# A change to a kernel

A Trainium2 kernel in raw Bass. Each change is traced through the code before it is run; then its result is given, and at the end why.

## The inputs

From the reference program:

~~~python
D_MODEL = 1024
BATCH = 1
SEQ = 512
DEPTH = 1
DEC_BATCH = 8
DEC_SEQ = 8
PAST_LEN = 2048
PAGE_SIZE = 128
SW_HEADS = 8
SW_KV_HEADS = 2
SW_GROUP = SW_HEADS // SW_KV_HEADS
SW_HEAD_DIM = 64
WINDOW = 128
SW_BLOCK = 128
HG_HEADS = 4
HG_KEY_DIM = 128
HG_VAL_DIM = 128
HG_CHUNK = 64
MEM_LEN = 256
MX_HEADS = 4
MX_HEAD_DIM = 128
SW_Q = SW_HEADS * SW_HEAD_DIM
SW_KV = SW_KV_HEADS * SW_HEAD_DIM
HG_K = HG_HEADS * HG_KEY_DIM
HG_V = HG_HEADS * HG_VAL_DIM
MX_W = MX_HEADS * MX_HEAD_DIM
N_BRANCH = 3
IN_SIZES = (SW_Q, SW_KV, SW_KV, HG_K, HG_K, HG_V, HG_V, MX_W, N_BRANCH * D_MODEL)
IN_WIDTH = sum(IN_SIZES)
IN_OFFSETS = tuple(int(o) for o in np.cumsum(IN_SIZES)[:-1])
D_FF = ((8 * D_MODEL + 3 * 256 - 1) // (3 * 256)) * 256
ALPHA = (2.0 * DEPTH) ** 0.25
BETA = (8.0 * DEPTH) ** -0.25
LN_EPS = 1e-5
RMS_EPS = 1e-6
kernel_name = 'hybrid_swa_sink_hgrn2_memory_decode_step'
~~~

The reference program's inputs, by name, type and shape:

~~~text
x_prompt: float32 [1, 512, 1024]
x_sample: float32 [8, 8, 1024]
cache_k_win: float32 [1, 8, 128, 2, 64]
cache_v_win: float32 [1, 8, 128, 2, 64]
state_hgrn: float32 [1, 8, 4, 128, 128]
cache_mem_k: float32 [1, 8, 256, 4, 128]
cache_mem_v: float32 [1, 8, 256, 4, 128]
mem_prompt: float32 [1, 256, 1024]
ln0_w: float32 [1024]
ln0_b: float32 [1024]
w_in: float32 [1, 1024, 6400]
w_up_sw: float32 [1, 512, 1024]
w_up_hg: float32 [1, 512, 1024]
w_up_mx: float32 [1, 512, 1024]
sw_sinks: float32 [1, 8]
hg_lower_bound: float32 [2, 512]
hg_norm_w: float32 [1, 128]
w_mem_kv: float32 [1, 1024, 1024]
w_o: float32 [1, 1024, 1024]
ln1_w: float32 [1, 1024]
ln1_b: float32 [1, 1024]
w_ffn_in: float32 [1, 1024, 5632]
w_ffn_out: float32 [1, 2816, 1024]
ln2_w: float32 [1, 1024]
ln2_b: float32 [1, 1024]
~~~

## The kernel

This version passes the check below. Parts that the changes do not touch are left out, as marked.

~~~python
from contextlib import ExitStack
import numpy as np
import concourse.bass as bass
from concourse import mybir
F32 = mybir.dt.float32
F32R = mybir.dt.float32r
BF16 = mybir.dt.bfloat16
ALU = mybir.AluOpType
ACT = mybir.ActivationFunctionType
AX = mybir.AxisListType
P = 128
D = 1024
KT = D // P
SEQ, NB, NS = 512, 8, 8
T = SEQ + NB * NS
TH = T // 2
WIN, MEM = 128, 256
NBLK = SEQ // P
# ... lines 19 to 28 left out
def shape_constants():
# ... lines 30 to 49 left out
    own8 = (np.arange(P)[:, None] // NS == np.arange(NB)[None, :]).astype(np.float32)
    return {
        "c_negd": negd, "c_negs": negs, "c_masks": masks,
# ... lines 53 to 66 stand in the diff
    def unit(name, k0, nk, c0, nc_):
        units.append((name, k0, nk, c0, nc_))
        return len(units) - 1
    def full(kind, idx, name, c0):
        u = unit(name, 0, KT, c0, P)
        for half in range(2):
            outs[kind, idx, half] = [(u, k, k) for k in range(KT)]
    order = []
    def plan(keys):
        order.extend(keys)
    for idx in range(8):
# ... lines 78 to 81 left out
    for kind, c0 in (("mq", C_MQ), ("hq", C_HQ), ("hf", C_HF), ("hi", C_HI), ("hg", C_HG)):
        proj += [(kind, h, c0 + h * P) for h in range(4)]
    for kind, idx, c0 in proj:
        full(kind, idx, "sq" if kind == "sq" else "w_in", idx if kind == "sq" else c0)
        plan([(kind, idx, 0), (kind, idx, 1)])
    for br in range(3):
        for c in range(0, KT, 2):
            for cc in (c, c + 1):
                full(f"gate{br}", cc, "w_in", C_GATE + GATE_OF[br] * D + cc * P)
                plan([(f"gate{br}", cc, 0), (f"gate{br}", cc, 1)])
            u = unit(f"up{br}", 0, 4, c * P, 2 * P)
            for cc in (c, c + 1):
# ... lines 94 to 113 stand in the diff
        parts = []
        for k0 in range(0, FT_, 8):
            nk = min(8, FT_ - k0)
            u = unit("ffn_out", k0, nk, c * P, P)
            parts += [(u, k, k0 + k) for k in range(nk)]
        outs["y", c, half] = parts
        plan([("y", c, half)])
# ... lines 121 to 172 stand in the diff
            out((kind, j, 1))
            if kind in ("sk", "sv"):
                steps.append(("turn", kind, j))
    steps.append(("wk",))
    state["side"], state["pos"] = att, 0
    for kind in ("mq", "hq", "hf", "hi", "hg"):
        for j in range(4):
# ... lines 180 to 182 left out
            if kind == "hi":
                steps.append(("turn", kind, j))
    while state["pos"] < len(att) + 2:
# ... lines 186 to 198 stand in the diff
                        steps.append(("rms_sum", after))
                    if after == 3:
                        steps += [("rms", h) for h in range(4)]
# ... lines 202 to 239 stand in the diff
for _s in SCHEDULE:
    if _s[0] == "out" and _s[1] in ("o", "y"):
        Y_NO[1 + (_s[1] == "y"), _s[3], _s[2]] = len(Y_NO) + 1
OUT_CHUNKS = {0: [(0, 128), (128, 128), (256, 32)], 1: [(288, 128), (416, 96), (512, 64)]}
def build_decoder_layer(nc, a, outs_):
    ctx = ExitStack()
    with ctx:
        place = {"at": 16512}
        def sb(name, shape, dt, offset=None):
            size = int(np.prod(shape[1:])) * mybir.dt.size(dt)
            if offset is None:
                offset = place["at"]
                place["at"] += -(-size // 32) * 32
            return nc.alloc_sbuf_tensor_at(name, list(shape), dt, offset=offset)
        def sem(name):
# ... lines 255 to 263 stand in the diff
        SMALL = sb("small", [P, 9], F32)
        SINK = sb("sinks8", [P, 9], F32)
# ... lines 266 to 275 left out
        SG = [sb(f"gate{i}", [P, TH], F32) for i in range(4)]
        FT = [sb(f"to_turn{i}", [P, T], F32, sg0 + 4 * T * i) for i in range(2)]
# ... lines 278 to 288 left out
        MKTM = sb("mem_k_tokens", [P, 2, 512], F32, o)
        proj0 = place["at"]
        SQ = sb("sq", [P, 4, T], F32)
        MQ = sb("mq", [P, 4, T], F32)
        HQ = sb("hq", [P, 4, T], F32)
        HB = sb("hb", [P, 4, T], F32)
        HK = sb("hk", [P, 4, T], F32)
        HV = sb("hv", [P, NBLK + 1, 512], F32)
        HG = sb("hg", [P, 4, T], F32)
        skv = place["at"]
        SK = sb("sk", [P, T], F32)
        SV = sb("sv", [P, NBLK + 1, P], F32)
        mkv = place["at"]
        MKT = sb("mem_kT", [P, 4, MEM], F32)
        MV = sb("mem_v", [P, 2, 512], F32)
# ... lines 304 to 308 left out
        XS = [sb(f"x_tokens{i}", [P, D], F32, arena + 4096 * i if i < 3 else hv0 + 4096 * (i - 3))
              for i in range(5)]
        hg0 = hv0 + (NBLK + 1) * 512 * 4
# ... lines 312 to 322 stand in the diff
        RRS = sb("rms_rstd", [P, 8, TH], F32, hs)
        RSQ = sb("rms_squares", [P, 2, TH], F32, hs + 8 * TH * 4)
        MASKS = sb("masks", [P, 8, P], F32)
        RST = sb("reset", [P, T], BF16)
        STATE = sb("state", [P, 4, P], F32)
# ... lines 328 to 333 left out
        SIN = sb("sample_state", [P, NB, P], F32, mkv)
# ... lines 335 to 342 left out
        Y = sb("pre_norm", [P, KT, T], F32, o); o += KT * T * 4
        SQR = sb("squares", [P, KT, TH], F32, o); o += KT * TH * 4
# ... lines 345 to 351 stand in the diff
        silu_tanh, gate_used, ex_free = sem("silu_tanh"), sem("gate_used"), [sem(f"ex_free{i}") for i in range(2)]
        ident_in, vec_in, sink_in, attc_in, mask_in = (
            sem(n) for n in ("ident_in", "vec_in", "sink_in", "attc_in", "mask_in"))
        memx_in = [sem(f"memx_in{i}") for i in range(2)]
        xs_in = [sem(f"xs_in{i}") for i in range(5)]
        vecT_ready, setup_done, lb_shifted, lb_exp = (
            sem(n) for n in ("vecT_ready", "setup_done", "lb_shifted", "lb_exp"))
        x_var, x_rstd, x_scaled, xT_ready, x_lo_done = (
            sem(n) for n in ("x_var", "x_rstd", "x_scaled", "xT_ready", "x_lo_done"))
        memT_ready, mem_hi_done, turn_ready = sem("memT_ready"), sem("mem_hi_done"), sem("turn_ready")
        f_ready, logf_done = sem("f_ready"), sem("logf_done")
        cache_in, cacheT_ready, sample_q = sem("cache_in"), sem("cacheT_ready"), sem("sample_q")
        ring_in = [sem(f"ring_in{i}") for i in range(4)]
        ring_used, memK_turned, mkb_used, qm_ready = (
            sem(n) for n in ("ring_used", "memK_turned", "mkb_used", "qm_ready"))
        scores_ready, max_ready, p_exp, p_ready, pT_ready, pv_ready = (
            sem(n) for n in ("scores_ready", "max_ready", "p_exp", "p_ready", "pT_ready", "pv_ready"))
        d_ready, e_ready, ekq_ready, a_ready, a_sum, kT_ready, ho_ready = (
            sem(n) for n in ("d_ready", "e_ready", "ekq_ready", "a_ready", "a_sum", "kT_ready", "ho_ready"))
        state_in, vb_ready, state_out, kv_stored = (
            sem(n) for n in ("state_in", "vb_ready", "state_out", "kv_stored"))
        rms_sq, rms_sum, rms_rstd, branch_split = (
            sem(n) for n in ("rms_sq", "rms_sum", "rms_rstd", "branch_split"))
        mix_split, y_ready, mean_ready, centered, squared, var_ready, ln_rstd = (
            sem(n) for n in ("mix_split", "y_ready", "mean_ready", "centered", "squared", "var_ready", "ln_rstd"))
        hidden_done, ln_scaled, ln_hi, ln_lo, outT_ready = (
            sem(n) for n in ("hidden_done", "ln_scaled", "ln_hi", "ln_lo", "outT_ready"))
        out_dma = [sem(f"out_dma{i}") for i in range(2)]
        cache_moved, prompt_state_out = sem("cache_moved"), sem("prompt_state_out")
# ... lines 381 to 387 left out
        hg_no = {u: i for i, u in enumerate(hg_units)}
        first_use, last_use = {}, {}
        for key in ORDER:
# ... lines 391 to 395 left out
        def unit_used(eng, u):
            if u in inner_no:
                eng.wait_ge(w_used, inner_no[u])
            else:
                eng.wait_ge(out_ready, OUT_NO[last_use[u][0]] + 1)
# ... lines 401 to 423 left out
            return ap.unsqueeze(1).to_broadcast([ap.shape[0], n, ap.shape[1]])
        def f32(ap):
# ... lines 426 to 432 stand in the diff
                        (raw[:, :, 64:128], w[:, :, (c0 + 4) * 64:(c0 + 4) * 64 + 64])]
            if name == "up0":
                w = a["w_up_sw"].rearrange("(g k p) n -> g p k n", g=2, p=64)
                v = raw[:, :, :].rearrange("p (k c) n -> p k (c n)", k=4)
                return [(v[64 * g:64 * g + 64], w[g, :, :, c0:c0 + ncols]) for g in range(2)]
            src = {"mem": "w_mem_kv", "w_in": "w_in", "up1": "w_up_mx", "up2": "w_up_hg", "w_o": "w_o",
                   "ffn_in": "w_ffn_in", "ffn_out": "w_ffn_out"}[name]
            w = a[src].rearrange("(k p) n -> p k n", p=P)[:, k0:k0 + nk, c0:c0 + ncols]
# ... lines 441 to 450 stand in the diff
            return (P * n, P, LEVELS) if n < NBLK else (SEQ, NB * NS, SAMPLE_LEVELS)
        def lo_of(u):
            return P if u[:2] == ("w", 0) else 0
        def keys_free(eng, b):
            eng.wait_ge(memK_turned, b + 1)
            if b >= 2:
                last = b - 2
                if last % 4 < 3:
                    eng.wait_ge(mkb_used, 3 * (last // 4) + last % 4 + 1)
                else:
                    eng.wait_ge(scores_ready, att_no["ms", last // 4] + 1)
# ... lines 462 to 473 left out
        def _(pe):
            uses = [0] * 8
            def take(bank, *what):
                if uses[bank]:
                    pe.wait_ge(bank_free[bank], uses[bank])
                uses[bank] += 1
                if what:
                    bank_use[what] = (bank, uses[bank])
# ... lines 482 to 488 stand in the diff
                bank = take(main_bank(key))
                if kind == "mem":
                    saved(pe, "memx", 1, 0)
# ... lines 492 to 502 left out
                for i, (u, tile, k) in enumerate(parts):
                    if first_use[u] == (key, i):
# ... lines 505 to 511 stand in the diff
                    if last_use[u] == (key, i) and u in inner_no:
                        mm.then_inc(w_used, 1)
                mm.then_inc(out_ready, 1)
            def main_pair(c):
                keys = ("y", c, 0), ("y", c, 1)
# ... lines 517 to 519 left out
                for unit in dict.fromkeys(u for u, _, _ in parts):
                    pe.wait_ge(w_hi, unit + 1)
                    pe.wait_ge(w_lo, unit + 1)
                    for half in range(2):
                        bank = banks[half]
                        for i, (u, tile, k) in enumerate(parts):
# ... lines 526 to 532 stand in the diff
                            if last_use[u] == (keys[half], i) and u in inner_no:
                                mm.then_inc(w_used, 1)
                        if unit == parts[-1][0]:
# ... lines 536 to 542 left out
            def turn_keys(b):
                keys = ring_tile()
# ... lines 545 to 552 left out
            def scores(u):
                kind, no = u[0], att_no[u]
                if kind == "w":
                    n, g = u[1:]
                    lo = lo_of(u)
# ... lines 558 to 564 left out
                elif kind == "ws":
# ... lines 566 to 570 left out
                    for kv in range(2):
                        for b in range(NB):
                            r, c = b // 2, 2 * (b % 2) + kv
                            dst = banks[r // 2][32 * c:32 * c + 32, 192 * (r % 2):192 * (r % 2) + 192]
# ... lines 575 to 623 left out
            def values(u):
# ... lines 625 to 637 left out
                elif kind == "ws":
                    for kv in range(2):
                        for b in range(NB):
                            r, c = b // 2, 2 * (b % 2) + kv
                            dst = bank[64 * kv:64 * kv + 64, 32 * b:32 * b + 32]
# ... lines 643 to 664 left out
            def hgrn_pairs(u):
# ... lines 666 to 669 left out
                nl = len(levels)
                pe.wait_ge(ekq_ready, no + 1)
# ... lines 672 to 679 left out
            def hgrn_out(u):
# ... lines 681 to 684 left out
                pe.wait_ge(a_sum, no + 1)
                saved(pe, "kT", no)
                if n < NBLK:
# ... lines 688 to 694 stand in the diff
                    mm = pe.matmul(sbank[:, 0:P], KTM[no % 2][:], v, start=True, stop=True)
                else:
# ... lines 697 to 703 stand in the diff
                    for i in range(2):
                        sbank = take(T0_ + i, "state", no, i)
                        mm = pe.matmul(sbank[:, :], KTM[no % 2][0:w, :], VB[:, 4 * i:4 * i + 4, :],
                                       start=True, stop=True)
                mm.then_inc(ho_ready, 1)
            for s in SCHEDULE:
# ... lines 710 to 712 left out
                elif what == "setup":
                    pe.wait_ge(vec_in, 128)
                    pe.transpose(take(V_, "vec")[:, 0:57], VR[0:57, :], IDENT[0:57, 0:57]).then_inc(vecT_ready, 1)
# ... lines 716 to 737 left out
                elif what == "turn_mem":
                    idx = rest[0]
                    out_saved(pe, ("mem", idx, 0))
                    src = MKT[:, idx, :] if idx < 4 else FT[0][:, 0:MEM]
# ... lines 742 to 745 left out
                elif what == "turn":
# ... lines 747 to 750 left out
                    src = SK if kind == "sk" else FT[idx % 2]
                    for t, (t0, n) in enumerate(TOKENS):
                        if kind == "sk" and t < NBLK - 1:
                            continue
                        dst = b0[0:n, P * t:P * t + P] if t < NBLK else b1[0:n, 0:P]
                        mm = pe.transpose(dst, src[:, t0:t0 + n], IDENT[:])
                    mm.then_inc(turn_ready, 1)
                elif what == "wk":
                    pe.wait_ge(cache_in, 32)
                    for i in range(2):
                        bank = take(T0_ + i, "cacheT", i)
# ... lines 762 to 768 stand in the diff
                elif what == "C":
                    (hgrn_out if rest[0] == "h" else values)(rest)
                elif what == "rms_sum":
                    h = rest[0]
                    for half in range(2):
                        pe.wait_ge(rms_sq, 2 * h + half + 1)
                        bank = take(V_, "rms", h, half)
# ... lines 776 to 788 stand in the diff
                    bank = take(T0_, "var", ln, half)
                    for c in range(KT):
                        pe.wait_ge(squared, 16 * (ln - 1) + 8 * half + c + 1)
# ... lines 792 to 803 left out
        def _(sp):
            sp.dma_start(IDENT[:], a["c_ident"]).then_inc(ident_in, 16)
# ... lines 806 to 815 stand in the diff
                    saved(sp, "outT", i, 0)
                    saved(sp, "outT", i, 1)
                    dst = outs_["y_p"][t0:t0 + n, :] if t0 < SEQ else outs_["y_s"]
                    sp.dma_start(dst, OUTT[i % 2][0:n, :]).then_inc(out_dma[i % 2], 16)
                    i += 1
            for s in out_dma:
                sp.wait_ge(s, 48)
        @block.gpsimd
        def _(pool):
            def load(sem_, dst, src):
                pool.dma_start(dst, src).then_inc(sem_, 16)
# ... lines 827 to 839 left out
            def load_ring(i):
# ... lines 841 to 846 left out
                src = a["mem_k_s"] if i < 8 else a["mem_v_s"]
# ... lines 848 to 894 left out
        def _(act):
            steps = [0]
# ... lines 897 to 912 left out
            def copy(dst, src):
                return act.activation(dst, src, ACT.Copy)
# ... lines 915 to 943 left out
            def softmax_exp(u):
# ... lines 945 to 952 left out
                lo, w = lo_of(u), {"ws": 192}.get(kind, 256)
# ... lines 954 to 960 left out
                else:
                    for s in range(4 if kind == "mp" else 1):
                        src = BANK[S0_ + s // 2][:, 256 * (s % 2):256 * (s % 2) + 256]
# ... lines 964 to 967 left out
            def save_probs_T(u):
# ... lines 969 to 978 left out
                else:
                    c0 = lo_of(u) // P
                    for i in range(2):
                        src = BANK[T0_ + i][:, :].rearrange("p (a c t) -> p a c t", a=2, c=2)
# ... lines 983 to 1001 left out
            def hgrn_decays(u):
# ... lines 1003 to 1005 left out
                nl = len(levels)
# ... lines 1007 to 1021 left out
            def save_decayed_keys(u):
                no = hg_no[u]
                w = hg_cols(u[1])[1]
# ... lines 1025 to 1040 stand in the diff
                    copy(VEC[:, 0:57], BANK[V_][:, 0:57]).then_inc(bank_free[V_], 1)
                    saved(act, "vec")
                    act.wait_ge(lb_shifted, 1)
                    act.activation(LBT[:, 0:8], LBT[:, 0:8], ACT.Exp).then_inc(lb_exp, 1)
                elif what == "memx":
                    t = rest[0]
                    act.wait_ge(memT_ready, t + 1)
# ... lines 1048 to 1054 stand in the diff
                elif what == "rstd0":
                    act.wait_ge(x_var, 1)
# ... lines 1057 to 1070 left out
                elif what == "turn_mem":
# ... lines 1072 to 1074 left out
                    dst = (MKTM if idx < 4 else MV)[:, :, P * (idx % 4):P * (idx % 4) + P]
                    copy(dst, BANK[V_][:, 0:MEM].rearrange("p (c n) -> p c n", c=2)).then_inc(bank_free[V_], 1)
                elif what == "turn":
# ... lines 1078 to 1081 left out
                    if kind == "sk":
                        copy(SKTM[:, 0, :], b0[:, 384:512]).then_inc(bank_free[T0_], 1)
                        copy(SKTM[0:64, 1, :], b1[0:64, 0:P]).then_inc(bank_free[T1_], 1)
                    else:
                        full = SV[:, 0:4, :] if kind == "sv" else HV[:, 0:4, P * idx:P * idx + P]
                        tail = SV[0:64, 4, :] if kind == "sv" else HV[0:64, 4, P * idx:P * idx + P]
# ... lines 1088 to 1127 left out
                elif what == "center":
                    ln, half = rest
# ... lines 1130 to 1138 left out
                elif what == "var":
                    ln, half = rest
# ... lines 1141 to 1162 left out
        def _(dve):
# ... lines 1164 to 1170 left out
            def main(key):
# ... lines 1172 to 1194 left out
                elif kind[:2] == "up":
# ... lines 1196 to 1199 left out
                    dst = mix if kind == "up0" else gate
# ... lines 1201 to 1207 left out
                elif kind == "fu":
                    dve.wait_ge(out_ready, OUT_NO[key] + 1)
                    gate = SG[2 * (idx % 2) + half][:]
# ... lines 1211 to 1228 left out
            def softmax_max(u):
# ... lines 1230 to 1240 left out
                if kind[0] == "w":
                    lo, w = lo_of(u), {"ws": 192}.get(kind, 256)
                    for s in range(4):
                        kv, jj = s // 2, s % 2
                        if kind == "w":
                            bias, slope = NEGD[:, lo:w], 8.0 * 2.0 ** -(2 * u[2] + jj + 4 * kv + 1)
                            src = BANK[S0_ + kv][:, 256 * jj + lo:256 * jj + 256]
                        else:
                            bias, slope = NEGS[:, s, :], SMALL[:, 0:1]
                            src = BANK[S0_ + kv][:, 192 * jj:192 * jj + 192]
                        ins = dve.scalar_tensor_tensor(out=x[:, s, lo:w], in0=bias, scalar=slope, in1=src,
# ... lines 1252 to 1260 left out
                    dve.tensor_scalar(st[:, 4:8], st[:, 0:4], -0.125, None, ALU.mult).then_inc(max_ready, 1)
                else:
                    nbank = 2 if kind == "mp" else 1
                    for i in range(nbank):
                        src = BANK[S0_ + i][:, :].rearrange("p (s k) -> p s k", s=2)[:, 0:nbank]
# ... lines 1266 to 1270 left out
            def softmax_divide(u):
# ... lines 1272 to 1274 left out
                lo, w = lo_of(u), {"ws": 192}.get(kind, 256)
# ... lines 1276 to 1285 left out
                dve.tensor_tensor(x, x, bcast(st[:, 24:24 + ns], w - lo), ALU.mult).then_inc(p_ready, 1)
            window_units = [u for u in att_units if u[0][0] == "w"]
            n_window_exps = {u: i + 1 for i, u in enumerate(window_units)}
            def hgrn_distances(u):
                _, n, h = u
                t0, w, levels = hg_cols(n)
                e = E[hg_no[u] % 2]
                b = HB[:, h, t0:t0 + w]
                for i, m in enumerate(levels):
                    v = level_view(b, m)
                    dve.tensor_tensor(level_view(e[:, i, 0:w], m), v,
                                      v[:, :, m - 1:m].to_broadcast([P, w // (2 * m), 2 * m]), ALU.subtract)
                c = w if n < NBLK else NS
# ... lines 1299 to 1301 left out
            def hgrn_decayed(u):
# ... lines 1303 to 1305 left out
                nl = len(levels)
# ... lines 1307 to 1317 left out
                if n < NBLK:
                    dve.tensor_tensor(EK[:, :, :], e[:, :, :], over(k, 8), ALU.mult)
                else:
                    dve.tensor_tensor(EK[:, 0:nl, 0:w], e[:, 0:nl, 0:w], over(k, nl), ALU.mult)
                    dve.tensor_tensor(EK[:, 7, 0:w], e[:, 7, 0:w], k, ALU.mult)
                dve.tensor_tensor(QW[no % 2][:, 0:w], QE[:, 0:w], q, ALU.mult)
                dve.tensor_tensor(EQ[:, 0:nl, 0:w], e[:, 0:nl, 0:w], over(q, nl), ALU.mult).then_inc(ekq_ready, 1)
            def hgrn_mask(u):
                _, n, h = u
                no = hg_no[u]
                _, w, levels = hg_cols(n)
                nl = len(levels)
                dve.wait_ge(a_ready, no + 1)
                if n < NBLK:
                    for i in range(2):
                        src = BANK[S0_ + i][:, :].rearrange("p (l t) -> p l t", l=4)
                        dve.tensor_tensor(AM[:, 4 * i:4 * i + 4, :], src, MASKS[:, 4 * i:4 * i + 4, :], ALU.mult)\
                            .then_inc(bank_free[S0_ + i], 1)
                        saved(dve, "a", no, i)
                else:
                    src = BANK[S0_][:, :].rearrange("p (l t) -> p l t", l=4)
# ... lines 1339 to 1341 left out
                    if h:
# ... lines 1343 to 1351 stand in the diff
                no = hg_no[u]
                dve.wait_ge(ho_ready, no + 1)
                if n == 0:
                    dve.tensor_copy(STATE[:, h, :], BANK[T1_][:, 0:P]).then_inc(bank_free[T1_], 1)
# ... lines 1356 to 1359 left out
                else:
# ... lines 1361 to 1363 left out
                    for i in range(2):
                        o = SOUT[:, 4 * i:4 * i + 4, :]
                        dve.tensor_tensor(o, o, BANK[T0_ + i][:, :].rearrange("p (b e) -> p b e", b=4), ALU.add)\
                            .then_inc(bank_free[T0_ + i], 1)
# ... lines 1368 to 1380 stand in the diff
                    dve.memset(EPS[:, 0:1], LN_EPS)
                    dve.memset(EPS[:, 1:2], RMS_EPS)
# ... lines 1383 to 1416 left out
                elif what == "scale0":
# ... lines 1418 to 1420 left out
                    dve.tensor_scalar(x, x, BNV[0:TOKENS[t][1], t, 0:1], BNR[0:TOKENS[t][1], t:t + 1],
                                      ALU.subtract, ALU.mult).then_inc(x_scaled, 1)
                elif what == "ln0":
# ... lines 1424 to 1430 left out
                    if t == NBLK:
                        dve.wait_ge(attc_in, 48)
                elif what == "scan":
# ... lines 1434 to 1440 stand in the diff
                elif what == "A" and rest[0] != "h":
                    softmax_max(rest)
                elif what == "N":
# ... lines 1444 to 1446 left out
                elif what == "rms_sum":
# ... lines 1448 to 1454 left out
                    for half in range(2):
                        o = HQ[:, h, half * TH:half * TH + TH]
                        dve.tensor_tensor(RSQ[:, half, :], o, o, ALU.mult).then_inc(rms_sq, 1)
# ... lines 1458 to 1466 left out
                elif what == "branch":
                    br, j = rest
# ... lines 1469 to 1473 left out
                    src = (SQ, MQ, HQ)[br][:, j, :]
# ... lines 1475 to 1484 left out
                elif what == "center":
                    ln, half = rest
                    mb = MEAN_BANK[half]
# ... lines 1488 to 1492 left out
                elif what == "norm":
                    ln, half = rest
# ... lines 1495 to 1517 left out
def kernel(x_prompt, x_sample, cache_k_win, cache_v_win, state_hgrn, cache_mem_k, cache_mem_v, mem_prompt,
# ... lines 1519 to 1549 left out
    arrays, ins, outs = {}, {}, {}
    for name, value in data.items():
        value = np.ascontiguousarray(value)
        arrays[f"in_{name}"] = value
        ins[name] = nc.dram_tensor(f"in_{name}", value.shape, mybir.dt.from_np(value.dtype),
                                   kind="ExternalInput").ap()
    for name, shape in shapes.items():
        outs[name] = nc.dram_tensor(f"out_{name}", shape, F32, kind="ExternalOutput").ap()
# ... lines 1558 to 1566 left out
~~~

## The check

Each version is built for the chip and then run in the instruction-level simulator with its race detector on. The run must end, and the outputs must be finite and agree with the reference within bounds. A version can fail by a data race, a semaphore race, a deadlock, NaN or inf, wrong values, a read of memory that it has not written, or a refusal by the build. The simulator fills memory that was never written with NaN and refuses most reads of bytes that still belong to an earlier tile. The race detector takes semaphore waits and drains, with what follows from them, as order. Queue order serves between TensorE's matmuls and transposes, except in the row-tile case below; on another engine it does not order a compute instruction's write after an earlier compute instruction's read, whatever the distance. It also counts as data races, when nothing orders them, two engines on one PSUM bank and 32-partition quadrant, reads included; two matmuls from different row tiles of one tiling mode into one bank and quadrant; and two Pool instructions in which different Q7 cores both read or both write the same 16 partitions, the cores being counted from each operand's start partition. A wait on an engine's compute instruction covers its earlier compute instructions. Most reads of SBUF or PSUM bytes last written under another tensor's name are refused, padding included.

## Change 1, to the kernel above

~~~diff
--- before.py
+++ after.py
@@ -53,14 +53,16 @@
         "c_small": np.concatenate([slope8, own8], 1).astype(np.float32),
         "c_ident": np.eye(P, dtype=np.float32),
     }
-O_GROUPS = [[(c, half) for half in range(2)] for c in range(KT // 2)] + \
-    [[(c, half) for c in range(KT // 2, KT)] for half in range(2)]
-Y_PAIRED = 5
-Y_ORDER = [(c, half) for c in range(Y_PAIRED) for half in range(2)] + \
-    [(c, half) for half in range(2) for c in range(Y_PAIRED, KT)]
+def halves_order(tail):
+    return [(c, half) for c in range(tail) for half in range(2)] + \
+        [(c, 0) for c in range(tail, KT)] + [(c, 1) for c in range(KT - 1, tail - 1, -1)]
+O_TAIL, Y_TAIL = 3, 5
+Y_PAIRED = [*range(Y_TAIL), KT - 1]
 def ffn_order(j):
     if j == 0:
-        return [("fg", 0, 0), ("fu", 0, 0), ("fg", 0, 1), ("fu", 0, 1)]
+        return [("fg", 0, 0), ("fu", 0, 0), ("fg", 1, 0), ("fg", 0, 1), ("fu", 0, 1), ("fg", 1, 1)]
+    if j == 1:
+        return [("fu", 1, 0), ("fu", 1, 1)]
     return [(kind, j, half) for kind in ("fg", "fu") for half in range(2)]
 def weight_units():
     units, outs = [], {}
@@ -94,20 +96,18 @@
                 for half in range(2):
                     outs[f"up{br}", cc, half] = [(u, 2 * k + cc - c, k) for k in range(4)]
                     plan([(f"up{br}", cc, half)])
-    for group in O_GROUPS:
-        us = {}
-        for c, half in group:
-            if c not in us or len(group) > 2:
-                us[c] = unit("w_o", 0, KT, c * P, P)
-            outs["o", c, half] = [(us[c], k, k) for k in range(KT)]
-            plan([("o", c, half)])
+    last = None
+    for c, half in halves_order(O_TAIL):
+        if c != last:
+            u, last = unit("w_o", 0, KT, c * P, P), c
+        outs["o", c, half] = [(u, k, k) for k in range(KT)]
+        plan([("o", c, half)])
     for j in range(FT_):
         for kind, c0 in (("fg", j * P), ("fu", FF + j * P)):
             full(kind, j, "ffn_in", c0)
-        for key in ffn_order(j):
-            plan([key])
-    for c, half in Y_ORDER:
-        if c < Y_PAIRED and half:
+        plan(ffn_order(j))
+    for c, half in halves_order(Y_TAIL):
+        if c in Y_PAIRED and half:
             outs["y", c, 1] = parts
             plan([("y", c, 1)])
             continue
@@ -121,52 +121,69 @@
     return units, outs, order
 UNITS, OUTS, ORDER = weight_units()
 def schedule():
-    steps = [("init",), ("split", 0)]
+    steps = [("init",), ("split_hi", 0), ("split_lo", 0), ("split_hi", 1), ("split_lo", 1)]
     seen = set()
     number = {}
-    later = []
-    def out(key, defer=False):
+    def out(key, late=None, extras=()):
+        left, extras = [], list(extras)
         for u, _, _ in OUTS[key]:
             if u not in seen:
                 seen.add(u)
-                if u + 1 < len(UNITS):
-                    (later if defer else steps).append(("split", u + 1))
+                if u + 2 < len(UNITS):
+                    (left if late == "all" else steps).append(("split_hi", u + 2))
+                    (left if late else steps).append(("split_lo", u + 2))
+                steps.extend(extras)
+                extras = []
+        steps.extend(extras)
         number[key] = len(number)
         steps.append(("out",) + key)
+        return left
     att = [("ws",)] + [("w", n, g) for n in range(NBLK) for g in range(2)] + [("mp", n) for n in range(NBLK)]
     att += [("ms", 0), ("ms", 1)]
-    hg = []
+    hg = [None, None]
     for i, u in enumerate([("h", n, h) for n in range(NBLK + 1) for h in range(4)]):
         hg.append(u)
-        if i % 3 == 2:
+        if i % 5 == 4:
             hg.append(None)
     state = {"side": [], "pos": 0}
     def part(name, i):
         if 0 <= i < len(state["side"]) and state["side"][i] is not None:
             steps.append((name,) + state["side"][i])
     def slot(keys):
-        s = state["pos"]
+        s, left = state["pos"], []
+        hgrn = state["side"] is hg
+        if hgrn:
+            if keys and OUTS[keys[0]][0][0] not in seen:
+                u = OUTS[keys[0]][0][0]
+                seen.add(u)
+                steps.append(("split_hi", u + 2))
+                left = [("split_lo", u + 2)]
+            part("K", s)
+            part("N", s - 1)
+            part("D", s + 1)
         if keys:
-            out(keys[0])
+            left += out(keys[0], late="lo")
+        if hgrn:
+            part("P", s + 1)
         part("C", s - 2)
-        part("N", s - 1)
-        part("K", s)
+        if not hgrn:
+            part("N", s - 1)
         for key in keys[1:]:
             out(key)
-        part("B", s - 1)
-        part("A", s)
-        part("P", s + 1)
+        memory_sample = s < len(state["side"]) and state["side"][s] and state["side"][s][0] == "ms"
+        for name, i in (("B", s - 1), ("Q", s), ("A", s)) if memory_sample else (("Q", s), ("B", s - 1), ("A", s)):
+            part(name, i)
+        steps.extend(left)
         state["pos"] += 1
-    steps += [("memx", 0), ("memx", 1)]
+    steps += [("memx", 0), ("x_load",), ("memx", 1)]
     for idx in range(8):
         out(("mem", idx, 0))
-        steps += {0: [("stat", 0), ("stat", 1)], 1: [("stat", 2), ("stat", 3)],
-                  2: [("stat", 4), ("rstd0",), ("scale0", 0), ("setup",), ("scale0", 1)]}.get(idx, [])
-        if idx >= 3:
-            steps.append(("ln0", idx - 3))
-            if idx - 1 <= NBLK:
-                steps.append(("scale0", idx - 1))
+        steps += {1: [("stat", 0), ("stat", 1), ("stat", 2)],
+                  2: [("stat", 3), ("stat", 4), ("setup",)],
+                  3: [("rstd0",), ("scale0", 0), ("scale0", 1)]}.get(idx, [])
         steps.append(("turn_mem", idx))
+        if idx >= 4:
+            steps += [("ln0", idx - 4), ("scale0", idx - 2)] if idx < 7 else [("ln0", 3), ("ln0", 4)]
     for kind, n in (("sq", 4), ("sk", 1), ("sv", 1)):
         for j in range(n):
             out((kind, j, 0))
@@ -186,13 +203,11 @@
         slot([])
     state["side"], state["pos"] = hg, 0
     for br in range(3):
-        for j in range(4):
-            steps.append(("branch", br, j))
-        if br == 0:
-            part("P", 0)
         for c in range(0, KT, 2):
             for kind in (f"gate{br}", f"up{br}"):
                 for cc in (c, c + 1):
+                    if kind[:4] == "gate" and cc == (0 if br == 0 else 1):
+                        steps += [("branch", br, j) for j in range(4)]
                     slot([(kind, cc, 0), (kind, cc, 1)])
                     after = state["pos"] - len(hg) - 2
                     if 0 <= after < 4:
@@ -202,38 +217,45 @@
                     if kind == "up2":
                         steps.append(("mix", cc))
     pending = []
-    def summed(ln):
+    def summed():
         while pending:
-            steps.append(("mean", ln) + pending.pop(0))
-    for c, half in [ch for group in O_GROUPS for ch in group]:
+            steps.append(pending.pop(0))
+    def mean(ln, tail, half, c):
+        return ("mean", ln, half, c, c == 0, c == (tail if half else KT - 1))
+    for c, half in halves_order(O_TAIL):
         out(("o", c, half))
-        summed(1)
-        pending.append((half, c))
-        steps += {(KT // 2, 1): [("center", 1, 0)], (KT // 2 + 1, 1): [("var", 1, 0)],
-                  (KT // 2 + 2, 1): [("norm", 1, 0)]}.get((c, half), [])
-    summed(1)
+        summed()
+        pending.append(mean(1, O_TAIL, half, c))
+        steps += {(KT - 1, 1): [("center", 1, 0)], (KT - 2, 1): [("var", 1, 0)],
+                  (KT - 3, 1): [("norm", 1, 0)]}.get((c, half), [])
+    summed()
     steps.append(("center", 1, 1))
-    out(("fg", 0, 0))
+    first = ffn_order(0)
+    out(first[0])
     steps += [("var", 1, 1), ("norm", 1, 1)]
-    out(("fu", 0, 0), defer=True)
-    out(("fg", 0, 1))
-    steps += later
-    out(("fu", 0, 1))
+    late = [out(first[1], late="all"), out(first[2], late="all")]
+    out(first[3])
+    steps += late[0]
+    out(first[4])
+    steps += late[1]
+    out(first[5])
     for j in range(1, FT_):
         for key in ffn_order(j):
             out(key)
-    for c, half in Y_ORDER:
-        out(("y", c, half))
-        if not (c < Y_PAIRED and half):
-            summed(2)
-        pending.append((half, c))
-        steps += {(Y_PAIRED, 1): [("center", 2, 0)], (Y_PAIRED + 1, 1): [("var", 2, 0), ("norm", 2, 0)]}\
-            .get((c, half), [])
-    summed(2)
+    for c, half in halves_order(Y_TAIL):
+        extras = {(KT - 2, 1): [("center", 2, 0)], (KT - 3, 1): [("var", 2, 0), ("norm", 2, 0)]}
+        out(("y", c, half), extras=extras.get((c, half), ()))
+        if not (c in Y_PAIRED and half):
+            summed()
+        pending.append(mean(2, Y_TAIL, half, c))
+        if (c, half) == (KT - 1, 1):
+            summed()
+    summed()
     steps += [("center", 2, 1), ("store", 0), ("var", 2, 1), ("norm", 2, 1), ("store", 1)]
     return steps, number
 SCHEDULE, OUT_NO = schedule()
 MAIN_BANKS = 3
+NRAW, NHI = 4, 3
 S0_, S1_, T0_, T1_, V_ = 3, 4, 5, 6, 7
 MEAN_BANK = (V_, T1_)
 Y_NO = {}
@@ -255,9 +277,10 @@
             return ctx.enter_context(nc.semaphore(name))
         XH = sb("x_hi", [P, KT, T], F32R)
         XL = sb("x_lo", [P, KT, T], F32R)
-        RAW = [sb(f"w_raw{i}", [P, 8, P], F32) for i in range(3)]
-        WH = [sb(f"w_hi{i}", [P, 8, P], F32R) for i in range(2)]
-        WL = [sb(f"w_lo{i}", [P, 8, P], F32R) for i in range(2)]
+        raw0 = place["at"]
+        RAW = [sb(f"w_raw{i}", [P, 8, P], F32) for i in range(NRAW)]
+        WL = [sb(f"w_lo{i}", [P, 8, P], F32R, raw0 + 4096 * i) for i in range(NRAW)]
+        WH = [sb(f"w_hi{i}", [P, 8, P], F32R) for i in range(NHI)]
         IDENT = sb("ident", [P, P], F32)
         ONES = sb("ones", [P, P], F32)
         VEC = sb("vectors", [P, 64], F32)
@@ -312,11 +335,11 @@
         XT = [sb(f"x_normed{i}", [P, KT, P], F32, hg0 + 4096 * i) for i in range(2)]
         VR = sb("vector_rows", [64, P], F32, hg0 + 8192)
         E = [sb(f"decay{i}", [P, 8, P], F32, proj0 + 4096 * i) for i in range(2)]
+        ASB = [sb(f"a_sum{i}", [P, P], F32, proj0 + 8192 + 512 * i) for i in range(2)]
         hs = place["at"]
         AM = sb("a_masked", [P, 8, P], F32)
         EK = sb("decay_k", [P, 8, P], F32)
         EQ = sb("decay_q", [P, 8, P], F32)
-        ASB = sb("a_sum", [P, P], F32)
         QE = sb("exp_b", [P, P], F32)
         QW = [sb(f"q_exp_b{i}", [P, P], F32) for i in range(2)]
         KTM = [sb(f"k_tokens{i}", [P, P], F32) for i in range(2)]
@@ -345,7 +368,7 @@
         OUTT = [sb(f"out_tokens{i}", [P, D], F32, o + 4096 * i) for i in range(2)]
         assert o + 8192 <= 229368
         BANK = [ctx.enter_context(nc.psum_tensor(f"bank{i}", [P, 512], F32)) for i in range(8)]
-        raw_in = [sem(f"raw_in{i}") for i in range(3)]
+        raw_in = [sem(f"raw_in{i}") for i in range(NRAW)]
         w_hi, w_lo, w_used, out_ready = sem("w_hi"), sem("w_lo"), sem("w_used"), sem("out_ready")
         bank_free = [sem(f"bank_free{i}") for i in range(8)]
         dve_step, act_step, pool_step = sem("dve_step"), sem("act_step"), sem("pool_step")
@@ -426,7 +449,7 @@
             return ap.bitcast(F32)
         def unit_source(u):
             name, k0, nk, c0, ncols = UNITS[u]
-            raw = RAW[u % 3]
+            raw = RAW[u % NRAW]
             if name == "sq":
                 w = a["w_in"].rearrange("(k p) n -> p k n", p=P)
                 return [(raw[:, :, 0:64], w[:, :, c0 * 64:c0 * 64 + 64]),
@@ -441,10 +464,10 @@
             if ncols == 2 * P:
                 return [(raw[:, :, :].rearrange("p (k c) n -> p k (c n)", k=4), w)]
             return [(raw[:, 0:nk, :], w)]
-        raw_count, raw_full = [0, 0, 0], {}
+        raw_count, raw_full = [0] * NRAW, {}
         for u in range(len(UNITS)):
-            raw_count[u % 3] += 16 * len(unit_source(u))
-            raw_full[u] = raw_count[u % 3]
+            raw_count[u % NRAW] += 16 * len(unit_source(u))
+            raw_full[u] = raw_count[u % NRAW]
         def unit_tiles(u):
             return UNITS[u][2] * UNITS[u][4] // P
         def hg_cols(n):
@@ -482,7 +505,7 @@
                 return BANK[bank]
             def main(key):
                 kind, idx, half = key
-                if kind == "y" and idx < Y_PAIRED:
+                if kind == "y" and idx in Y_PAIRED:
                     if half == 0:
                         main_pair(idx)
                     return
@@ -505,7 +528,7 @@
                         pe.wait_ge(w_hi, u + 1)
                         pe.wait_ge(w_lo, u + 1)
                     hi, lo = moving(key, k)
-                    wh, wl = WH[u % 2][:, tile, :], WL[u % 2][:, tile, :]
+                    wh, wl = WH[u % NHI][:, tile, :], WL[u % NRAW][:, tile, :]
                     pe.matmul(bank[:, 0:n], wh, lo, start=(i == 0), stop=False)
                     pe.matmul(bank[:, 0:n], wl, hi, start=False, stop=False)
                     mm = pe.matmul(bank[:, 0:n], wh, hi, start=False, stop=(i == len(parts) - 1))
@@ -526,7 +549,7 @@
                             if u != unit:
                                 continue
                             hi, lo = moving(keys[half], k)
-                            wh, wl = WH[u % 2][:, tile, :], WL[u % 2][:, tile, :]
+                            wh, wl = WH[u % NHI][:, tile, :], WL[u % NRAW][:, tile, :]
                             pe.matmul(bank[:, 0:TH], wh, lo, start=(i == 0), stop=False)
                             pe.matmul(bank[:, 0:TH], wl, hi, start=False, stop=False)
                             mm = pe.matmul(bank[:, 0:TH], wh, hi, start=False, stop=(i == len(parts) - 1))
@@ -688,7 +711,7 @@
                     if n:
                         saved(pe, "state", no - 4)
                     bank = take(V_, "ho", no)
-                    pe.matmul(bank[:, 0:P], v, ASB[:], start=True, stop=(n == 0))
+                    pe.matmul(bank[:, 0:P], v, ASB[no % 2][:], start=True, stop=(n == 0))
                     if n:
                         pe.matmul(bank[:, 0:P], STATE[:, h, :], QW[no % 2][:], start=False, stop=True)
                     sbank = take(T1_, "state", no)
@@ -697,7 +720,7 @@
                     pe.wait_ge(state_in, 16 * (h + 1))
                     pe.wait_ge(vb_ready, h + 1)
                     bank = take(V_, "ho", no)
-                    pe.matmul(bank[:, 0:w], v, ASB[0:w, 0:w], start=True, stop=False, skip_group_check=True)
+                    pe.matmul(bank[:, 0:w], v, ASB[no % 2][0:w, 0:w], start=True, stop=False, skip_group_check=True)
                     for b in range(NB):
                         pe.matmul(bank[:, NS * b:NS * b + NS], SIN[:, b, :], QW[no % 2][:, NS * b:NS * b + NS],
                                   start=False, stop=(b == NB - 1), skip_group_check=True)
@@ -762,7 +785,7 @@
                         for k in range(4):
                             mm = pe.transpose(bank[:, P * k:P * k + P], KC[:, 4 * i + k, :], IDENT[:])
                     mm.then_inc(cacheT_ready, 1)
-                elif what == "A":
+                elif what == "Q":
                     (hgrn_pairs if rest[0] == "h" else scores)(rest)
                 elif what == "B" and rest[0] != "h":
                     turn_probs(rest)
@@ -776,13 +799,13 @@
                         pe.matmul(bank[:, 0:TH], ONES[:], RSQ[:, half, :], start=True,
                                   stop=True).then_inc(rms_sum, 1)
                 elif what == "mean":
-                    ln, half, c = rest
+                    ln, half, c, first, last = rest
                     pe.wait_ge(y_ready, Y_NO[ln, half, c])
                     mb = MEAN_BANK[half]
-                    bank = take(mb, "mean", ln, half) if c == 0 else BANK[mb]
+                    bank = take(mb, "mean", ln, half) if first else BANK[mb]
                     mm = pe.matmul(bank[:, 0:TH], ONES[:], Y[:, c, half * TH:half * TH + TH],
-                                   start=(c == 0), stop=(c == KT - 1))
-                    if c == KT - 1:
+                                   start=first, stop=last)
+                    if last:
                         mm.then_inc(mean_ready, 1)
                 elif what == "var":
                     ln, half = rest
@@ -806,10 +829,10 @@
             for i in range(2):
                 sp.dma_start(MX[i][:], a["mem_prompt"][P * i:P * i + P, :]).then_inc(memx_in[i], 16)
             for u in range(len(UNITS)):
-                if u >= 3:
-                    sp.wait_ge(w_lo, u - 2)
+                if u >= NRAW:
+                    unit_used(sp, u - NRAW)
                 for dst, src in unit_source(u):
-                    sp.dma_start(dst, src).then_inc(raw_in[u % 3], 16)
+                    sp.dma_start(dst, src).then_inc(raw_in[u % NRAW], 16)
             i = 0
             for half in range(2):
                 for t0, n in OUT_CHUNKS[half]:
@@ -1025,16 +1048,16 @@
                 act.wait_ge(kT_ready, no + 1)
                 copy(KTM[no % 2][0:w, :], BANK[T0_][0:w, 0:P]).then_inc(bank_free[T0_], 1)
             def split(u):
-                act.wait_ge(raw_in[u % 3], raw_full[u])
-                if u >= 2:
-                    unit_used(act, u - 2)
+                act.wait_ge(raw_in[u % NRAW], raw_full[u])
+                if u >= NHI:
+                    unit_used(act, u - NHI)
                 n = unit_tiles(u)
-                copy(WH[u % 2][:, 0:n, :], RAW[u % 3][:, 0:n, :]).then_inc(w_hi, 1)
+                copy(WH[u % NHI][:, 0:n, :], RAW[u % NRAW][:, 0:n, :]).then_inc(w_hi, 1)
             for s in SCHEDULE:
                 what, rest = s[0], s[1:]
                 if what == "out":
                     main(rest)
-                elif what == "split":
+                elif what == "split_hi":
                     split(rest[0])
                 elif what == "setup":
                     act.wait_ge(vecT_ready, 1)
@@ -1048,7 +1071,7 @@
                     for i in range(2):
                         copy(MH[:, 4 * i:4 * i + 4, P * t:P * t + P],
                              BANK[T0_ + i][:, :].rearrange("p (k t) -> p k t", k=4)).then_inc(mem_hi_done, 1)
-                elif what == "init":
+                elif what == "x_load":
                     for i in range(5):
                         src = a["x_sample"] if i == NBLK else a["x_prompt"][P * i:P * i + P, :]
                         act.dma_start(XS[i][0:TOKENS[i][1], :], src).then_inc(xs_in[i], 16)
@@ -1343,9 +1366,9 @@
                         dve.wait_ge(ho_ready, no)
                     dve.tensor_tensor(VB[:, :, :], over(HV[0:w, n, P * h:P * h + P], NB),
                                       bcast(SMALL[0:w, 1:9], P), ALU.mult).then_inc(vb_ready, 1)
-                if no:
-                    dve.wait_ge(ho_ready, no)
-                dve.tensor_reduce(ASB[0:w, 0:w], AM[0:w, 0:nl + 1, 0:w].rearrange("p l t -> p t l"), AX.X, ALU.add)\
+                if no >= 2:
+                    dve.wait_ge(ho_ready, no - 1)
+                dve.tensor_reduce(ASB[no % 2][0:w, 0:w], AM[0:w, 0:nl + 1, 0:w].rearrange("p l t -> p t l"), AX.X, ALU.add)\
                     .then_inc(a_sum, 1)
             def hgrn_state(u):
                 _, n, h = u
@@ -1368,13 +1391,13 @@
             def split(u):
                 dve.wait_ge(w_hi, u + 1)
                 n = unit_tiles(u)
-                dve.tensor_tensor(WL[u % 2][:, 0:n, :], RAW[u % 3][:, 0:n, :], f32(WH[u % 2][:, 0:n, :]),
+                dve.tensor_tensor(WL[u % NRAW][:, 0:n, :], RAW[u % NRAW][:, 0:n, :], f32(WH[u % NHI][:, 0:n, :]),
                                   ALU.subtract).then_inc(w_lo, 1)
             for s in SCHEDULE:
                 what, rest = s[0], s[1:]
                 if what == "out":
                     main(rest)
-                elif what == "split":
+                elif what == "split_lo":
                     split(rest[0])
                 elif what == "init":
                     dve.memset(ONES[:], 1.0 / D)
@@ -1434,7 +1457,7 @@
                     j = rest[0]
                     dve.wait_ge(logf_done, j + 1)
                     step(dve.tensor_tensor_scan(HB[:, j, :], RST[:], HB[:, j, :], 0.0, ALU.mult, ALU.add))
-                elif what == "P" and rest[0] == "h":
+                elif what == "D" and rest[0] == "h":
                     hgrn_distances(rest)
                 elif what == "K" and rest[0] == "h":
                     hgrn_decayed(rest)
~~~

### Trace

1. Hunks in order.
- `halves_order`, `O_TAIL`, `Y_TAIL`, `Y_PAIRED`, `ffn_order`: new key order for o, y and FFN j=0,1.
- `weight_units`: o units shared only by adjacent halves.
- `schedule`: split becomes `split_hi`/`split_lo`, two units ahead; `hg` starts with two None; the slot order changes; `mean` carries first/last; the x load moves.
- `NRAW, NHI = 4, 3`; WL is laid over RAW; WH has 3 slots; `ASB` becomes two tiles at proj0+8192.
- SP waits `unit_used(sp, u - NRAW)`; ACT waits `unit_used(act, u - NHI)`; `raw_in` has 4 entries.
- PE: "A" becomes "Q"; DVE: "P" becomes "D"; the `ho_ready` wait for ASB becomes `no - 1`.

2. Space. Before: 3 RAW + 2 WH + 2 WL = 7 tiles of 4096 bytes. After: 4 + 3 = 7, with WL sharing. ASB no longer takes a place of its own, 512 bytes less. No growth.

3. WL over RAW. DVE reads `RAW[u % NRAW][:, 0:n, :]` and writes the same addresses as `WL[u % NRAW][:, 0:n, :]`, element for element. ACT's read of RAW finishes first: `dve.wait_ge(w_hi, u + 1)`. PE reads WL after `w_lo`, so the bytes carry the w_lo name. For ffn_out, FT_ is 22, so pieces are 8, 8, 6 tiles and n = 6 covers what is read. The next DMA, u+4, waits until PE has used u, which implies `w_lo` and `w_hi` of u. Closed by `unit_used(sp, u - NRAW)`.

4. WH[u % 3]. ACT writes unit u after unit u-3 is used; PE could use u-3 only after its `w_lo`, so DVE's read is also finished. Units 0, 1, 2 need no wait. Ordered.

5. Could split-ahead deadlock? The first use of u issues `split_hi(u+2)`, waiting for u-1 to be used. In FFN name A=fg0, B=fu0, C=fg1, D=fu1, E the next. Keys run A0, B0, C0, A1, B1, C1. C is split before A0, waiting for the last o unit. D's split follows A1 and waits for A; E's follows B1 and waits for B. `fu 1 0` then splits F, waiting for C, finished by C1. SP loads E after A is used. No cycle.

6. y units. A key has three units u0..u0+2; its splits u0+3 and u0+4 wait for u0 and u0+1 to be used inside the key. PE has all of u0..u0+2 split without needing those. Order ends (5,0),(6,0),(7,0),(7,1),(6,1),(5,1); (7,1) reuses `parts` of (7,0), adjacent, and 7 is in `Y_PAIRED`. That agrees with `main_pair(7)`.

7. Mean groups. Half 0 runs c=0..7, last 7. Half 1 for o runs 0,1,2,7,6,5,4,3, last 3; for y 0..4,7,6,5, last 5. `c == (tail if half else KT - 1)` matches both. Is center(2,0) ahead of its mean? After (7,1), `summed()` flushes (7,0) and (7,1), and center is in the extras of (6,1). For o, `summed()` after (7,1) emits (7,0), then center(1,0). The Y_NO counts come from SCHEDULE order, the order DVE follows.

8. Hgrn positions. `hg` has 2+20+4 = 26 entries. Unit 0 sits at 2, so D(2) and P(2) come in slot 1, after branch 0. The last C, of position 24, is in slot 26; rms steps come at pos 28 to 31; branch 2 comes at pos 33. Nothing is dropped.

9. ASB bytes: SQ spans 4*576*4 = 9216 bytes, so 8192..9216 lies in SQ[3], read by branch(0,3). ASB's first write follows `a_ready`, which follows DVE's own `ekq_ready`, later than branch 0 on DVE. Whether branch's DVE part awaits ACT's read is in left-out lines. Reuse: unit no writes ASB[no%2] after `ho_ready >= no - 1`, so units 0..no-2 have been read. For no=2 that is 1, unit 0. Closed.

10. E reuse. D(s+1) writes the slot K of two units earlier read. With positions 2, 3, 4, D(4) in slot 3 follows N(2), which waits `a_ready` 1, after PE's `ekq_ready` 1. Ordered.

11. K(s) now precedes N(s-1) and C(s-2). Old DVE had passed `ho_ready` of s-2 in C, and `a_ready` of s-1 in N, before K(s) rewrote QW[no%2], EQ and EK. Does K wait itself? Lines 1307 to 1317 are left out, so this cannot be settled here. The printed N line in the old code waited on `ho_ready` though the preceding C already had, so explicit waits occur even where order implied them. If K waits for `ho_ready`, PE can reach C(s-2): its a_sum came from N in slot s-1.

12. Sample units 16..19 at positions 21..24. N(17), in slot 23, waits `ho_ready` 17, so PE must run C(16) of slot 23, which follows N in the list. PE's out of that slot has its weights from earlier slots, so PE gets there. C(16) takes T0_, last used by the key transpose of unit 17 and freed by ACT's `save_decayed_keys`. If ACT ran that only after P(24), which waits for D(24) behind N(17), there would be a cycle. The ACT dispatch is left out; a save in step A of slot 22 escapes it.

13. Attention. Q(s) before B(s-1) uses S banks whose readers ran in the slot before; memory samples keep B first, since `scores` there turns keys. Renames: PE handles "Q", DVE keeps "A" for `softmax_max`.

14. x load. ACT issues it after memx 0; stat 0 comes after mem 1 and each tile has its `xs_in`. PE needs nothing from x earlier. ln0(t) follows scale0(t) for every t: 0 and 1 scaled at idx 3, 2 to 4 at idx 4 to 6, ln0 0..4 at idx 4..7.

15. Weighing. No printed line fails. The riskiest new access, WL over RAW, is closed by `unit_used(sp, u - NRAW)` and `w_hi`. The open risk is step 11's missing order on QW and EK, a race if K lacks its own waits, then step 12's cycle. A pass is forecast, with moderate confidence.

Verdict before the run: it passes the check (chance of passing: 66 in 100).

### Result

The version failed with a data race.

~~~text
RaceCondition: Single-core race (core 0)
WRITE(q_exp_b1_128) without proper synchronization with prior op READ(q_exp_b1_128) which is PE instruction #2452, but this WRITE is only synchronized with PE instructions through #2438.
Prior Instruction I-3148 :  PE Matmult out=[dt.float32@bank7_set:[[512, 128], [1, 128]]] in=[dt.float32@q_exp_b1_128_set:[[128, 128], [1, 128]], dt.float32@state_135_set+128:[[512, 128], [1, 128]]] start_tensor_calc=False stop_tensor_calc=True tile_size=(128, 128) tile_position=(0, 0) 
Current Instruction I-12029 : DVE TensorTensor out=[dt.float32@q_exp_b1_128_set:[[128, 128], [1, 128]]] in=[dt.float32@exp_b_126_set:[[128, 128], [1, 128]], dt.float32@hq_98_set+1856:[[2304, 128], [1, 128]]] op=AluOpType.mult 
~~~

## Trying a fix

Step 11 found it. HQ offset 1856 = 3*576+128 makes the write unit 7's; STATE+128 makes PE #2452 unit 5's `hgrn_out`. `K` before `C` loses `ho_ready`; synchronization ends at #2438. `hgrn_decayed` needs `no - 1` completions before writing `QW[no % 2]`.

~~~diff
--- before.py
+++ after.py
@@ -1344,4 +1344,6 @@
                     dve.tensor_tensor(EK[:, 0:nl, 0:w], e[:, 0:nl, 0:w], over(k, nl), ALU.mult)
                     dve.tensor_tensor(EK[:, 7, 0:w], e[:, 7, 0:w], k, ALU.mult)
+                if no >= 2:
+                    dve.wait_ge(ho_ready, no - 1)
                 dve.tensor_tensor(QW[no % 2][:, 0:w], QE[:, 0:w], q, ALU.mult)
                 dve.tensor_tensor(EQ[:, 0:nl, 0:w], e[:, 0:nl, 0:w], over(q, nl), ALU.mult).then_inc(ekq_ready, 1)
~~~

The count `no - 1` covers unit `no - 2`, the last reader of that `QW` slot, for prompt and sample units alike. PE can reach that `hgrn_out`: its `a_sum` and weight splits come from earlier slots. EK passed unit 7's write, so it likely has its own wait. The risk is a cycle through ACT's left-out saves, already posed by the `ho_ready` wait before `VB`, or a later hidden race. A pass is likelier than not. Chance of passing: 77 in 100.

The patched version failed with a data race.

~~~text
RaceCondition: Single-core race (core 0)
WRITE(a_masked_123) without proper synchronization with prior op READ(a_masked_123) which is DVE instruction #465, but this WRITE is only synchronized with DVE instructions through #464.
Prior Instruction I-12111 : DVE TensorReduce wait:S[ho_ready]>=7 out=[dt.float32@a_sum0_121_set:[[128, 128], [1, 128]]] in=[dt.float32@a_masked_123_set:[[1024, 128], [1, 128], [128, 8]]] op=AluOpType.add axis=AxisListType.X  update:S[a_sum]++1
Current Instruction I-12117 : DVE TensorTensor wait:S[a_ready]>=10 out=[dt.float32@a_masked_123_set:[[1024, 128], [1, 512]]] in=[dt.float32@bank3_set:[[512, 128], [1, 512]], dt.float32@masks_133_set:[[1024, 128], [1, 512]]] op=AluOpType.mult  update:S[bank_free3]++1
~~~

### A second try, on top of the first

The QW race is gone; another that it hid shows. `ho_ready >= 7` marks unit 8's reduce (`no - 1`), DVE #465, reading AM; `a_ready >= 10` marks unit 9's mask product, writing AM, synchronized only through #464. Unit 8 stands at position 11, unit 9 at 12, a None at 13. Formerly `C` of unit 8 waited for `ho_ready` 9, after its `a_sum`, before `N` of unit 9. The change's slot order puts `N` first. A `K` there would wait for unit 8's `ho_ready` under the first patch, but slot 13 has none, and DVE queue order does not serve. Unit 19, before the None at 25, likely has the same gap. Every AM write needs the preceding reduce complete; `a_sum` counts exactly that, and waiting before both branches covers prompt and sample.

~~~diff
--- before.py
+++ after.py
@@ -1353,4 +1353,6 @@
                 _, w, levels = hg_cols(n)
                 nl = len(levels)
+                if no:
+                    dve.wait_ge(a_sum, no)
                 dve.wait_ge(a_ready, no + 1)
                 if n < NBLK:
~~~

`a_sum` rises once per unit, so the count `no` means the reduces of units 0 to `no - 1` are finished, before either branch writes AM. DVE itself issued those increments earlier, so the wait cannot close a cycle, and no memory is added. What remains is a fault further on: the sample units' `VB` wait, or the new mean and norm order, neither shown clean by this run. A pass remains likelier than not. Chance of passing: 74 in 100.

The patched version passed the check.

The pass confirms both waits together. The first patched run tested the `ho_ready` wait alone and reported the AM race next; the `a_sum` wait was not tested alone, and the patched version was not run on a chip. Both reported races are gone. What is given up is overlap: K's QW and EQ writes now wait for PE's `hgrn_out` of unit `no - 2`, even for units 2 to 5, whose slots have had no reader. Where N of the unit before follows K in the slot, it runs behind that wait too, and that count is higher than N's own `no - 1` for `ASB`.

## Why change 1 failed

For the check, DVE may rewrite a slot only where a wait or a drain, or what follows from one, puts the write after the slot's last read. For both tiles that order came from `dve.wait_ge(ho_ready, no + 1)` in `hgrn_state`, which the old slot order ran ahead of K and N. The lines that send DVE's step C to `hgrn_state` are left out; the messages agree with that reading. For `AM` reader and writer share an engine, and the check does not take DVE's queue as order there. The `a_sum` wait answers that rule; the runs do not show whether a chip would meet a fault at `AM`.

A chip could be harmed through `QW`: the Trainium skill's architecture page calls unsynced concurrent access to the same memory a real hazard, and K running early can give an older unit's matmul the newer unit's data (not run).

The trace in hindsight. Step 11 reached the place, with `QW[no%2]` named, but stopped at the question whether K waits itself, and step 15 still forecast a pass. Step 11 leaned on redundant waits in N as a hint that K might carry one. The printed code weighed the other way: with K after C, two slots needed no such wait, and the change doubled `ASB` and relaxed its wait while leaving `QW` at two. Placing units 5 and 7 in slot 10 would have made the overlap concrete.

Step 11's other names, EQ and EK, were not reported. The patched version writes EK ahead of its new `ho_ready` wait and passes, so likely an unprinted wait orders it. No step took up `AM`, although N also moved ahead of the C whose `ho_ready` wait covered the previous unit's `a_sum`; the run shows this at the None in slot 13. The None in slot 7, with unit 4's mask product, drew no report, so left-out lines likely order the write there. Step 12's possible cycle did not arise: the patched version keeps that schedule and passes. Step 10's account of E stands for the pair it traces.

To carry over. When a step that writes a slot is moved ahead of the step whose wait proved its old contents were read, count how many units are then live at once and compare that with the slot count, for every tile that the step writes and also where the schedule has gaps. Do not assume an unprinted wait that the old order had no need for.
